# A change to a kernel

A Trainium2 kernel in raw Bass. Each change is traced through the code before it is run; then its result is given, and at the end why.

## The inputs

From the reference program:

~~~python
D_MODEL = 1024
BATCH = 1
SEQ = 256
DEPTH = 2
HEAD_DIM = 64
D_MIX = D_MODEL
RET_HEADS = D_MIX // 4 // HEAD_DIM
RET_W = RET_HEADS * HEAD_DIM
SWA_HEADS = D_MIX // 2 // HEAD_DIM
SWA_KV_HEADS = 2
SWA_GROUP = SWA_HEADS // SWA_KV_HEADS
SWA_W = SWA_HEADS * HEAD_DIM
SWA_KV_W = SWA_KV_HEADS * HEAD_DIM
CONV_CH = D_MIX - RET_W - SWA_W
CONV_GROUPS = 4
CONV_GROUP_DIM = CONV_CH // CONV_GROUPS
CONV_WIDTH = 31
WINDOW = 128
BLOCK = 128
RET_CHUNK = 128
ROPE_THETA = 500000.0
ROPE_DIM = HEAD_DIM // 4
RET_ROPE_THETA = 10000.0
D_FF = 256 * ((8 * D_MODEL // 3 + 255) // 256)
N_EXPERTS = 8
TOP_K = 2
D_FF_EXPERT = 7 * D_MODEL // 2
EPS = 1e-6
NEG_INF = -1e30
N_DENSE = (DEPTH + 1) // 2
N_MOE = DEPTH // 2
D_IN = 4 * RET_W + SWA_W + 2 * SWA_KV_W + 2 * CONV_CH
SPLITS = [RET_W, 2 * RET_W, 3 * RET_W, 4 * RET_W, 4 * RET_W + SWA_W,
          4 * RET_W + SWA_W + SWA_KV_W, 4 * RET_W + SWA_W + 2 * SWA_KV_W]
_drawn_inputs = setup_inputs
def setup_inputs(seed: int = 0) -> dict:
    key = jax.random.key(seed)
    ks = jax.random.split(key, 24)
    f32 = jnp.float32
    def nrm(k, shape, scale):
        return jax.random.normal(k, shape, f32) * scale
    return {
        "x": nrm(ks[0], (BATCH, SEQ, D_MODEL), 1.0),
        "norm_mix_g": 1.0 + nrm(ks[1], (DEPTH, D_MODEL), 0.02),
        "w_in": nrm(ks[2], (DEPTH, D_MODEL, D_IN), D_MODEL ** -0.5),
        "ret_gn_g": 1.0 + nrm(ks[3], (DEPTH, RET_W), 0.02),
        "attn_sinks": nrm(ks[4], (DEPTH, SWA_HEADS), 0.5),
        "conv_dw_w": nrm(ks[5], (DEPTH, CONV_WIDTH, CONV_CH), CONV_WIDTH ** -0.5),
        "conv_dw_b": nrm(ks[6], (DEPTH, CONV_CH), 0.02),
        "conv_ln_g": 1.0 + nrm(ks[7], (DEPTH, CONV_CH), 0.02),
        "conv_ln_b": nrm(ks[8], (DEPTH, CONV_CH), 0.02),
        "conv_pw_w": nrm(ks[9], (DEPTH, CONV_GROUPS, CONV_GROUP_DIM, CONV_GROUP_DIM), CONV_GROUP_DIM ** -0.5),
        "w_out": nrm(ks[10], (DEPTH, D_MIX, D_MODEL), D_MIX ** -0.5),
        "norm_ffn_g": 1.0 + nrm(ks[11], (DEPTH, D_MODEL), 0.02),
        "ffn_w_gate": nrm(ks[12], (N_DENSE, D_MODEL, D_FF), D_MODEL ** -0.5),
        "ffn_w_up": nrm(ks[13], (N_DENSE, D_MODEL, D_FF), D_MODEL ** -0.5),
        "ffn_w_down": nrm(ks[14], (N_DENSE, D_FF, D_MODEL), D_FF ** -0.5),
        "moe_router": nrm(ks[15], (N_MOE, D_MODEL, N_EXPERTS), D_MODEL ** -0.5),
        "moe_w_gate": nrm(ks[16], (N_MOE, N_EXPERTS, D_MODEL, D_FF_EXPERT), D_MODEL ** -0.5),
        "moe_w_up": nrm(ks[17], (N_MOE, N_EXPERTS, D_MODEL, D_FF_EXPERT), D_MODEL ** -0.5),
        "moe_w_down": nrm(ks[18], (N_MOE, N_EXPERTS, D_FF_EXPERT, D_MODEL), D_FF_EXPERT ** -0.5),
        "final_norm_g": 1.0 + nrm(ks[19], (D_MODEL,), 0.02),
    }
def setup_inputs(seed=0):
    import zlib
    import numpy as np
    out = dict(_drawn_inputs(seed))
    spreads = {}
    factors = {'ret_gn_g': 13.156,
     'attn_sinks': 8.801,
     'conv_ln_b': 3.444,
     'final_norm_g': 22.808,
     'conv_dw_b': 2.795,
     'conv_ln_g': 4.72,
     'norm_ffn_g': 3.585}
    for name, (base, spread) in spreads.items():
        noise = np.random.default_rng([zlib.crc32(name.encode()), seed]).standard_normal(out[name].shape)
        drawn = base * np.exp(spread * noise) if base else spread * noise
        out[name] = __import__('jax').numpy.asarray(drawn.astype(out[name].dtype))
    for name, factor in factors.items():
        out[name] = (out[name] * factor).astype(out[name].dtype)
    return out
~~~

## The kernel

This version passes the check below. Parts that the changes do not touch are left out, as marked.

~~~python
from contextlib import ExitStack
import numpy as np
import concourse.bass as bass
from concourse import mybir
F32 = mybir.dt.float32
F32R = mybir.dt.float32r
BF16 = mybir.dt.bfloat16
I32 = mybir.dt.int32
ALU = mybir.AluOpType
ACT = mybir.ActivationFunctionType
AX = mybir.AxisListType.X
P = 128
SEQ, DM = 256, 1024
DEPTH = 2
NT = SEQ // P
KD = DM // P
HD = 64
RH, RW = 4, 256
SH, SG = 8, 4
CC, CW = 256, 31
NC_CH = CC // P
FF = 2816
FE = 3584
NE = 8
EPS = 1e-6
# ... lines 26 to 30 left out
WIN_UNITS, WOUT_UNITS = 9, 4
MIX_UNITS = WIN_UNITS + WOUT_UNITS
FC = FF // 256
EC = FE // 512
FFN_BASE = MIX_UNITS
MIX_BASE = [0, MIX_UNITS + 3 * FC]
MOE_BASE = MIX_BASE[1] + MIX_UNITS
ITEM = 6 * EC
assert ITEM % TURN == 0
WIN_ORDER = [8, 7, 4, 5, 6, 0, 1, 2, 3]
CONST = {}
_at = 0
for _n, _w in (("ident", P), ("mean", P), ("ones", P), ("before", P), ("slot0", P), ("slot1", P),
               ("ret_cos", NT * 32), ("ret_sin", NT * 32), ("swa_cos", NT * 8), ("swa_sin", NT * 8),
               ("decay", RH * 384), ("band", 2 * P), ("rev8", NE), ("idx8", NE)):
    CONST[_n] = (_at, _w)
    _at += _w
NCONST = _at
def shape_constants():
    c = np.zeros((P, NCONST), np.float32)
    def put(name, value):
        a, w = CONST[name]
        c[:, a:a + w] = np.asarray(value, np.float32).reshape(-1, w)
# ... lines 54 to 58 left out
    put("slot0", np.tile(p, (P, 1)))
    put("slot1", np.tile(p + P, (P, 1)))
    for name, theta, half in (("ret", 10000.0, 32), ("swa", 500000.0, 8)):
        inv = (1.0 / (np.float32(theta) ** (np.arange(half, dtype=np.float32) / np.float32(half)))).astype(np.float32)
        ang = np.arange(SEQ, dtype=np.float32)[:, None] * inv[None, :]
        for f, g in (("cos", np.cos), ("sin", np.sin)):
            put(f"{name}_{f}", g(ang).astype(np.float32).reshape(NT, P, half).transpose(1, 0, 2))
# ... lines 66 to 72 stand in the diff
    put("idx8", np.tile(np.arange(NE), (P, 1)))
    return c
def trunk(nc, t_in, out):
    ctx = ExitStack()
    with ctx:
        def sb(name, shape, dt=F32):
            return ctx.enter_context(nc.sbuf_tensor(name, shape, dt))
# ... lines 80 to 91 left out
        t_hi = sb("t_hi", [P, KD, SEQ], F32R)
        t_lo = sb("t_lo", [P, KD, SEQ], F32R)
# ... lines 94 to 97 left out
        work = sb("work", [P, NT * 1792])
# ... lines 99 to 103 left out
        conv = sb("conv", [P, NC_CH, SEQ])
        conv_sq = sb("conv_sq", [P, NC_CH, SEQ])
        conv_rstd = sb("conv_rstd", [P, SEQ])
        pw = sb("pw", [P, NC_CH, P])
        scores = [h[:, :, :].rearrange("p t n -> p (t n)")[:, 0:1536], sb("scores1", [P, 1536])[:, :]]
        ident_bf = sb("ident_bf", [P, P], BF16)
        band_bf = sb("band_bf", [P, 2 * P], BF16)
        probs_t = sb("probs_t", [P, SG, 384])
        sq_t = sb("sq_t", [P, SG, SEQ])
# ... lines 113 to 119 stand in the diff
        small = sb("small", [P, 256])
        table = sb("table", [P, 4], I32)
        h_t = work[:, 0:KD * SEQ].rearrange("p (k n) -> p k n", k=KD)
# ... lines 123 to 132 stand in the diff
            return const[:, a:a + w]
        ident, before, ones, mean = (const_ap(n) for n in ("ident", "before", "ones", "mean"))
        raw_loaded = [sem(f"raw_loaded{i}") for i in range(RAW)]
        hi_done, lo_done, multiplied = sem("hi_done"), sem("lo_done"), sem("multiplied")
        vec_step, act_step, pool_step = sem("vec_step"), sem("act_step"), sem("pool_step")
        const_loaded, router_loaded = sem("const_loaded"), sem("router_loaded")
# ... lines 139 to 142 left out
        x_updated = sem("x_updated")
# ... lines 144 to 146 left out
        stored = sem("stored")
        names = """chan_loaded chan_turned chan_done sinks_loaded pw_loaded pw_zeroed pads_zeroed
            gate_done glu_done z_copied conv_done conv_mean conv_centred conv_squared conv_var conv_var_eps
# ... lines 150 to 156 stand in the diff
        logits_made, top_two, second_exp, chosen, ranked, routed, table_made = (
            sem(n) for n in "logits_made top_two second_exp chosen ranked routed table_made".split())
        picks_made, x_gathered, x_hi, x_lo, g_turned, g_copied, y_copied, scattered, x_final = (
            sem(n) for n in "picks_made x_gathered x_hi x_lo g_turned g_copied y_copied scattered x_final".split())
# ... lines 161 to 163 left out
        def load_unit(sp, c, turn, source, split_dims=None):
            if not (isinstance(turn, int) and c + 6 * turn < RAW):
                sp.wait_ge(lo_done, u_count(c - RAW, turn))
            dst = raw[:, c % RAW, :].rearrange("p (k n) -> p k n", k=source.shape[1])
            sp.dma_start(dst, source).then_inc(raw_loaded[c % RAW], 16)
        def split_hi(act, c, turn):
            act.wait_ge(raw_loaded[c % RAW], 16 * (turn + (c // RAW + 1)))
            if not (isinstance(turn, int) and c + 6 * turn < SPLIT):
                act.wait_ge(multiplied, u_count(c - SPLIT, turn))
            act.activation(w_hi[:, c % SPLIT, :], raw[:, c % RAW, :], ACT.Copy).then_inc(hi_done, 1)
        def split_lo(dve, c, turn):
            dve.wait_ge(hi_done, u_count(c, turn))
            dve.tensor_tensor(w_lo[:, c % SPLIT, :], raw[:, c % RAW, :], w_hi[:, c % SPLIT, :].bitcast(F32),
                              ALU.subtract).then_inc(lo_done, 1)
        def unit(c, k):
            return [w[:, c % SPLIT, :].rearrange("p (k n) -> p k n", k=k) for w in (w_hi, w_lo)]
# ... lines 180 to 186 stand in the diff
        def tokens2(b):
            return b[:, :].rearrange("p (t n) -> p t n", t=2)
        HI_LO = ((0, 0), (0, 1), (1, 0))
        win_v = [t_in["w_in"][l].rearrange("(k p) n -> p k n", p=P) for l in range(DEPTH)]
        wout_v = [t_in["w_out"][l].rearrange("(k p) n -> p k n", p=P) for l in range(DEPTH)]
        fg_v, fu_v = (t_in[n][0].rearrange("(k p) n -> p k n", p=P) for n in ("ffn_w_gate", "ffn_w_up"))
        fd_v = t_in["ffn_w_down"][0].rearrange("(k p) n -> p k n", p=P)
        eg_v, eu_v, ed_v = (t_in[n][0].rearrange("e (k p) n -> p e k n", p=P)
                            for n in ("moe_w_gate", "moe_w_up", "moe_w_down"))
# ... lines 196 to 202 stand in the diff
        def _(sp):
            def load_layer_vectors(l):
                s = S[l]
                if l:
                    sp.wait_ge(S[0]["chan_turned"], 1)
                    sp.wait_ge(S[0]["y_lo_done"], 8)
                sp.dma_start(chan_rows[0:CW, :], t_in["conv_dw_w"][l]).then_inc(s["chan_loaded"], 16)
                for r, n in enumerate(("conv_dw_b", "conv_ln_g", "conv_ln_b", "ret_gn_g")):
                    sp.dma_start(chan_rows[CW + r:CW + r + 1, :], t_in[n][l:l + 1, :]).then_inc(s["chan_loaded"], 16)
                sp.dma_start(sinks[:, :], t_in["attn_sinks"][l:l + 1, :].broadcast_to([P, SH])).then_inc(s["sinks_loaded"], 16)
                sp.wait_ge(s["pw_zeroed"], 1)
                for g in range(4):
                    a = 64 * (g % 2)
                    sp.dma_start(pw[a:a + 64, g // 2, a:a + 64], t_in["conv_pw_w"][l, g]).then_inc(s["pw_loaded"], 16)
            def load_mixer(l, first, last):
# ... lines 218 to 227 stand in the diff
                sp.dma_start(gain_rows[n * KD:(n + 1) * KD, :], g.rearrange("(k p) -> k p", p=P)).then_inc(gain_loaded, 16)
            sp.dma_start(const[:, :], t_in["constants"]).then_inc(const_loaded, 16)
            load_mixer(0, 0, 2)
# ... lines 231 to 235 left out
            with sp.Fori(0, (FC - 1) // 2) as it:
                for j in range(2):
                    a = c + 2 + 3 * j
                    cols = bass.ds(it * 512 + (256 + 256 * j), 256)
                    load_unit(sp, a, it, fg_v[:, :, cols])
                    load_unit(sp, a + 1, it, fd_v[:, bass.ds(it * 4 + 2 * j, 2), :])
                    load_unit(sp, a + 2, it, fu_v[:, :, cols])
            load_unit(sp, c + 3 * FC - 1, 0, fd_v[:, 2 * (FC - 1):2 * FC, :])
            load_layer_vectors(1)
            load_mixer(1, 0, MIX_UNITS)
            sp.wait_ge(S[1]["y_lo_done"], 8)
            sp.dma_start(router, t_in["moe_router"][0].rearrange("(k p) e -> p k e", p=P)).then_inc(router_loaded, 16)
            def load_item(e, turn):
                c = MOE_BASE
                def pair(c, turn, view, chunk, rows):
                    for k in range(2):
                        if rows:
                            source = view[:, e, bass.ds(chunk * 4 + 2 * k, 2), :]
# ... lines 254 to 267 left out
            sp.wait_ge(logits_made, 1)
            sp.dma_start(gain_last, t_in["final_norm_g"].unsqueeze(0).broadcast_to([P, DM])).then_inc(last_gain_loaded, 16)
            sp.wait_ge(table_made, 1)
# ... lines 271 to 275 left out
            for t in range(NT):
                sp.wait_ge(h_normed, 8 + t + 1)
                sp.dma_start(out_v[:, t, :], h[:, t, :]).then_inc(stored, 16)
            sp.wait_ge(stored, 16 * NT)
        @block.gpsimd
        def _(pool):
# ... lines 282 to 286 left out
            def rope(heads, first, half, tab, done):
                view = z[:, :, first:first + heads * HD].rearrange("p t (h d) -> p t h d", d=HD)
# ... lines 289 to 326 left out
            def make_picks(e, n, slots):
# ... lines 328 to 340 left out
                for t in range(NT):
                    pool.tensor_scalar(pick_g[:, t, :], slots, mine[:, t:t + 1], mine[:, 2 + t:3 + t],
                                       ALU.is_equal, ALU.mult).then_inc(picks_made, 1)
# ... lines 344 to 354 left out
        def _(act):
            def sum_squares(t, part, first, width):
                act.activation(h[:, t, first:first + width], x[:, t, first:first + width], ACT.Square,
                               accum_out=squares[:, t, part:part + 1]).then_inc(sq_summed, 1)
            def turn_h(n):
                dst = h_t if n == 3 else t_hi
                for b in range(4):
                    act.wait_ge(h_turned, 4 * n + b + 1)
                    for k in range(2 * b, 2 * b + 2):
                        act.activation(dst[:, k, :], bank[4 + b][:, (k % 2) * 256:(k % 2 + 1) * 256], ACT.Copy,
                                       scale=gain_cols[:, n * KD + k:n * KD + k + 1]).then_inc(t_hi_done, 1)
            def round_y(l, k, src, scale=None):
                for i in range(2):
                    act.activation(t_hi[:, k + i, :], src[:, i * 256:(i + 1) * 256], ACT.Copy,
                                   scale=scale[i] if scale else 1.0).then_inc(S[l]["y_hi_done"], 1)
            def mixer(l):
                s = S[l]
                c = MIX_BASE[l]
                def copy_turned():
                    for b in range(3):
                        act.wait_ge(s["sq_turned"], b + 1)
                        if b < 2:
                            act.activation(sq_t[:, 2 * b:2 * b + 2, :], tokens2(bank[4 + b]),
                                           ACT.Copy).then_inc(s["sqt_copied"], 1)
                        else:
                            act.activation(sk_t[:, :], bank[6][:, 0:256], ACT.Copy).then_inc(s["sqt_copied"], 1)
                def exps(g):
                    act.wait_ge(s["score_max"], g + 1)
                    for i in range(2):
                        for p in range(SG):
                            n = g * 8 + i * 4 + p
                            act.activation(score_view(g, p, i), score_bank(g, p, i), ACT.Exp, scale=HD ** -0.5,
                                           bias=small[:, 32 + n:33 + n],
                                           accum_out=small[:, 48 + n:49 + n]).then_inc(s["probs_made"], 1)
                    act.activation(small[:, 96 + 8 * g:104 + 8 * g], small[:, 112 + 8 * g:120 + 8 * g],
                                   ACT.Exp).then_inc(s["sink_exp"], 1)
                def copy_probs(g):
# ... lines 392 to 398 stand in the diff
                               ACT.Copy).then_inc(s["chan_done"], 1)
                for q in range(WIN_UNITS):
# ... lines 401 to 406 stand in the diff
                    elif q > 1:
                        b = WIN_ORDER[q]
                        dst, src = z[:, :, b * 256:(b + 1) * 256], tokens2(bank[q % 2])
                        if b in (4, 5):
# ... lines 411 to 448 stand in the diff
            act.wait_ge(gain_turned, 1)
            act.activation(gain_cols[:, :], bank[2][:, 0:4 * KD], ACT.Copy).then_inc(gain_done, 1)
            act.wait_ge(gain_done, 1)
            split_hi(act, 0, 0)
# ... lines 453 to 456 left out
            def act_gate(c, turn, m):
                act.wait_ge(multiplied, u_count(c, turn))
# ... lines 459 to 461 left out
            def round_ffn(m):
                act.wait_ge(hid_made, m + 1)
                act.activation(act_hi[:, :], hid[:, :], ACT.Copy).then_inc(hid_hi, 1)
# ... lines 465 to 478 left out
            for t in range(NT):
                for i in range(2):
                    act.wait_ge(x_updated, 4 + 2 * t + i + 1)
# ... lines 482 to 493 left out
            def round_hid(m):
                act.wait_ge(hid_turned, m + 1)
                act.activation(act_hi[:, :], bank[2][:, :], ACT.Copy).then_inc(hid_hi, 1)
# ... lines 497 to 547 left out
        def _(dve):
# ... lines 549 to 553 left out
            def norm(n):
# ... lines 555 to 559 left out
                dve.tensor_scalar(small[:, 2:4].unsqueeze(2), total, 1.0 / DM, EPS, ALU.mult, ALU.add).then_inc(ms_done, 1)
# ... lines 561 to 569 left out
            def turn_h(n):
                for b in range(4):
                    dve.wait_ge(t_hi_done, KD * n + 2 * b + 2)
# ... lines 573 to 577 left out
            def rest_y(l, k, src, n, scale=None):
                for i in range(2):
                    dve.wait_ge(S[l]["y_hi_done"], n + 2)
                    o, a, b = t_lo[:, k + i, :], src[:, i * 256:(i + 1) * 256], t_hi[:, k + i, :].bitcast(F32)
                    if scale:
                        ins = dve.scalar_tensor_tensor(out=o, in0=a, scalar=scale[i], in1=b, op0=ALU.mult, op1=ALU.subtract)
                    else:
                        ins = dve.tensor_tensor(o, a, b, ALU.subtract)
                    ins.then_inc(S[l]["y_lo_done"], 1)
            def mixer(l):
                s = S[l]
                c = MIX_BASE[l]
                taps = [(k, i) for k in range(CW) for i in range(NC_CH)]
                def tap(k, i):
                    v, w = glu[:, i, k:k + SEQ], chan[:, i, k:k + 1]
                    if k == 0:
                        ins = dve.tensor_scalar(conv[:, i, :], v, w, chan[:, i, CW:CW + 1], ALU.mult, ALU.add)
                    else:
                        dve.wait_ge(s["conv_done"], (k - 1) * NC_CH + i + 1)
# ... lines 597 to 602 stand in the diff
                    top = small[:, 176 + 8 * g:184 + 8 * g]
                    for k, v in enumerate((a, b)):
                        link(dve.tensor_reduce(top[:, 4 + 2 * k:6 + 2 * k], tokens2(v), AX, ALU.max))
                    link(dve.tensor_reduce(top[:, 0:4], last[:, :].rearrange("p (h n) -> p h n", h=SG), AX, ALU.max))
                    own = sinks[:, g * SG:(g + 1) * SG].unsqueeze(1).broadcast_to([P, 2, SG])
                    dve.wait_ge(s["sinks_loaded"], 16)
                    top = top.rearrange("p (i h) -> p i h", i=2)
                    link(dve.scalar_tensor_tensor(out=top, in0=top, scalar=HD ** -0.5, in1=own, op0=ALU.mult, op1=ALU.max))
                    neg = small[:, 32 + 8 * g:40 + 8 * g].rearrange("p (i h) -> p i h", i=2)
                    link(dve.tensor_scalar(neg, top, -1.0, None, ALU.mult))
                    dve.tensor_tensor(small[:, 112 + 8 * g:120 + 8 * g].rearrange("p (i h) -> p i h", i=2), own,
                                      neg, ALU.add).then_inc(s["score_max"], 1)
                def scale_probs(g):
                    dve.wait_ge(s["probs_made"], 8 * g + 8)
                    dve.wait_ge(s["sink_exp"], g + 1)
                    r = small[:, 160 + 8 * g:168 + 8 * g]
                    link(dve.tensor_tensor(r, small[:, 48 + 8 * g:56 + 8 * g], small[:, 96 + 8 * g:104 + 8 * g], ALU.add))
                    link(dve.reciprocal(r, r))
                    for i in range(2):
                        v = (scores[g][:, 0:1024] if i else scores[g][:, 1024:1536]).rearrange("p (h n) -> p h n", h=SG)
                        dve.tensor_tensor(v, v, r[:, 4 * i:4 * i + 4].unsqueeze(2).broadcast_to([P, SG, v.shape[2]]),
                                          ALU.mult).then_inc(s["probs_scaled"], 1)
                for q in range(WIN_UNITS):
                    split_lo(dve, c + q + 2, 0)
                    if q == 1:
                        dve.wait_ge(s["gate_done"], 1)
                        dve.wait_ge(multiplied, c + 2)
                        dve.wait_ge(S[0]["pads_zeroed"], 1)
# ... lines 631 to 665 stand in the diff
                link(dve.tensor_reduce(mu, o, AX, ALU.add))
                link(dve.tensor_scalar(mu, mu, 1.0 / HD, None, ALU.mult))
                link(dve.tensor_tensor(ret_o[:, :, :], o, wide(mu), ALU.subtract))
                square = rope_a[:, :].rearrange("p (g d) -> p g d", d=HD)
                link(dve.tensor_tensor(square, ret_o[:, :, :], ret_o[:, :, :], ALU.mult))
                link(dve.tensor_reduce(var, square, AX, ALU.add))
                dve.tensor_scalar(rstd, var, 1.0 / HD, EPS, ALU.mult, ALU.add).then_inc(s["ret_var"], 1)
                dve.wait_ge(s["ret_std"], 1)
                link(dve.tensor_tensor(ret_o[:, :, :], ret_o[:, :, :], wide(rstd), ALU.mult))
# ... lines 675 to 687 stand in the diff
            turn_h(0)
            split_lo(dve, 1, 0)
            mixer(0)
            norm(1)
            turn_h(1)
            def make_hid(c, turn, m, up):
                dve.wait_ge(multiplied, u_count(c, turn))
# ... lines 695 to 698 left out
                dve.tensor_tensor(hid[:, :], gact[:, :], up[:, :], ALU.mult).then_inc(hid_made, 1)
# ... lines 700 to 716 left out
            dve.wait_ge(multiplied, c + 3 * FC)
            dve.wait_ge(x_updated, 4)
            for t in range(NT):
                for i in range(2):
                    v = x[:, t, i * 512:(i + 1) * 512]
                    dve.tensor_tensor(v, v, bank[4 + 2 * t + i][:, :], ALU.add).then_inc(x_updated, 1)
# ... lines 723 to 837 left out
        def _(pe):
# ... lines 839 to 853 left out
            def rows_by_weights(dst, c, turn):
                w = unit(c, KD)
                for t in range(NT):
                    for k in range(KD):
                        for a, b in HI_LO:
                            ins = pe.matmul(dst[:, t * 256:(t + 1) * 256], (t_hi, t_lo)[a][:, k, t * P:(t + 1) * P],
                                            w[b][:, k, :], start=(k == 0 and (a, b) == (0, 0)),
                                            stop=(k == KD - 1 and (a, b) == (1, 0)))
                ins.then_inc(multiplied, 1)
            def weights_by_rows(dst, c, turn, arrived=None):
# ... lines 864 to 872 left out
                ins.then_inc(multiplied, 1)
            def mixer(l):
# ... lines 875 to 901 left out
                                ins.then_inc(s["score_made"], 1)
                def turn_probs(g):
                    pe.wait_ge(s["probs_scaled"], 2 * g + 2)
# ... lines 905 to 929 stand in the diff
                        pe.wait_ge(s["gate_done"], 1)
                    elif q == 3:
                        pe.wait_ge(s["glu_done"], 1)
                    elif q > 3:
                        pe.wait_ge(s["z_copied"], q - 3)
# ... lines 935 to 940 left out
                    if q == 5:
                        turn_attention()
                    elif q == 6:
# ... lines 944 to 981 stand in the diff
                    for t in range(NT):
# ... lines 983 to 994 stand in the diff
            turn_rows(0)
            turn_channels(0)
            mixer(0)
# ... lines 998 to 1002 left out
            def ffn_down(c, turn, m, last=False):
                pe.wait_ge(lo_done, u_count(c, turn))
# ... lines 1005 to 1013 left out
                ins.then_inc(multiplied, 1)
            pe.wait_ge(lo_done, c + 1)
# ... lines 1016 to 1018 left out
            pe.wait_ge(lo_done, c + 2)
            weights_by_rows(bank[2], c + 1, 0)
            with pe.Fori(0, (FC - 1) // 2) as it:
                for j in range(2):
                    a, m = c + 2 + 3 * j, it * 2 + (1 + j)
                    pe.wait_ge(lo_done, u_count(a, it))
# ... lines 1025 to 1027 left out
                    pe.wait_ge(lo_done, u_count(a + 2, it))
# ... lines 1029 to 1035 left out
            pe.wait_ge(router_loaded, 16)
            for k in range(KD):
                pe.wait_ge(t_hi_done, 3 * KD + k + 1)
# ... lines 1039 to 1147 left out
def kernel(**inputs):
# ... lines 1149 to 1153 left out
    t_in = {n[3:]: nc.dram_tensor(n, a.shape, mybir.dt.from_np(a.dtype), kind="ExternalInput").ap()
# ... lines 1155 to 1158 left out
~~~

## The check

Each version is built for the chip and then run in the instruction-level simulator with its race detector on. The run must end, and the outputs must be finite and agree with the reference within bounds. A version can fail by a data race, a semaphore race, a deadlock, NaN or inf, wrong values, a read of memory that it has not written, or a refusal by the build. The simulator fills memory that was never written with NaN and refuses most reads of bytes that still belong to an earlier tile.

## Change 1, to the kernel above

~~~diff
--- before.py
+++ after.py
@@ -66,7 +66,8 @@
     lg = np.log(1.0 - 2.0 ** (-5.0 - np.arange(RH)))
     rel = np.arange(SEQ)[None, :] - p[:, None]
     near = np.where(rel[None] >= 0, np.exp(np.maximum(rel, 0)[None] * lg[:, None, None]), 0.0) * HD ** -0.5
-    put("decay", np.concatenate([near, near[:, :, :P]], 2).transpose(1, 0, 2))
+    near = near.transpose(1, 0, 2)
+    put("decay", np.concatenate([near.reshape(P, -1), near[:, :, :P].reshape(P, -1)], 1))
     i, j = p[:, None], p[None, :]
     put("band", np.concatenate([np.where(j > i, 0.0, NEG), np.where(j <= i, 0.0, NEG)], 1) * HD ** 0.5)
     put("rev8", np.tile(NE - np.arange(NE), (P, 1)))
@@ -113,7 +114,7 @@
         sk_t = sb("sk_t", [P, SEQ])
         rq_t = sb("rq_t", [P, 2, SEQ])
         rk_t = sb("rk_t", [P, 2, SEQ])
-        ret_s = sb("ret_s", [P, RH, 384])
+        ret_s = sb("ret_s", [P, RH * 384])
         ret_o = sb("ret_o", [P, NT * RH, HD])
         rope_a = sb("rope_a", [P, 512])
         rope_b = sb("rope_b", [P, 512])
@@ -123,10 +124,10 @@
         y_exp = work[:, 0:DM]
         gain_last = work[:, DM:2 * DM]
         router = work[:, 2560:2560 + KD * NE].rearrange("p (k e) -> p k e", k=KD)
-        pick = ret_s[:, 0, 0:256].rearrange("p (t n) -> p t n", t=NT)
-        pick_g = ret_s[:, 1, 0:256].rearrange("p (t n) -> p t n", t=NT)
-        pick_gt = ret_s[:, 2, 0:256]
-        mine = ret_s[:, 3, 0:4]
+        pick = ret_s[:, 0:256].rearrange("p (t n) -> p t n", t=NT)
+        pick_g = ret_s[:, 256:512].rearrange("p (t n) -> p t n", t=NT)
+        pick_gt = ret_s[:, 512:768]
+        mine = ret_s[:, 768:772]
         bank = [ctx.enter_context(nc.psum_tensor(f"bank{i}", [P, 512], F32)) for i in range(8)]
         def const_ap(name):
             a, w = CONST[name]
@@ -150,7 +151,7 @@
             conv_std conv_scaled conv_act conv_mixed swa_roped ret_roped sq_turned sqt_copied score_made
             score_max probs_made sink_exp probs_scaled probs_turned probs_copied attended rq_turned
             rqt_copied ret_scored ret_decayed ret_attended ret_gate ret_var ret_std ret_normed ret_turned
-            y_hi_done y_lo_done""".split()
+            y_hi_done y_lo_done out_made far_taps""".split()
         S = [{n: sem(f"{n}_{l}") for n in names} for l in range(DEPTH)]
         gate_acted, hid_made, hid_hi, hid_lo = sem("gate_acted"), sem("hid_made"), sem("hid_hi"), sem("hid_lo")
         hid_turned = sem("hid_turned")
@@ -180,7 +181,11 @@
         def score_view(g, p, i):
             return scores[g][:, p * 256:(p + 1) * 256] if i else scores[g][:, 1024 + p * P:1024 + (p + 1) * P]
         SCORE_BANKS = ([4, 5, 6], [7, 2, 3])
-        RET_BANKS = (5, 6, 2, 3)
+        PROB_BANKS = ([4, 5, 6], [7, 0, 1])
+        RET_BANKS = (5, 2, 3)
+        ATTENDED = (4, 6)
+        OUT_BANKS = (0, 1, 4, 6)
+        OUT_ORDER = (1, 2, 3, 0)
         def score_bank(g, p, i):
             a, b, c = SCORE_BANKS[g]
             return bank[(a, b)[p // 2]][:, (p % 2) * 256:(p % 2 + 1) * 256] if i else bank[c][:, p * P:(p + 1) * P]
@@ -196,7 +201,7 @@
         x_v = t_in["x"][0].rearrange("(t p) n -> p t n", p=P)
         out_v = out[0].rearrange("(t p) n -> p t n", p=P)
         gains = [t_in[n][l] for l in range(DEPTH) for n in ("norm_mix_g", "norm_ffn_g")]
-        PARTS = [1, WOUT_UNITS, 2, WOUT_UNITS, 1]
+        PARTS = [1, 2, 2, 2, 1]
         SUMMED = [NT * sum(PARTS[:n + 1]) for n in range(5)]
         block = ctx.enter_context(nc.Block())
         @block.sync
@@ -218,10 +223,11 @@
                 c = MIX_BASE[l]
                 for q in range(first, last):
                     if q < WIN_UNITS:
-                        view, b = win_v[l], WIN_ORDER[q]
+                        b = WIN_ORDER[q]
+                        load_unit(sp, c + q, 0, win_v[l][:, :, b * 256:(b + 1) * 256])
                     else:
-                        view, b = wout_v[l], q - WIN_UNITS
-                    load_unit(sp, c + q, 0, view[:, :, b * 256:(b + 1) * 256])
+                        b = OUT_ORDER[q - WIN_UNITS]
+                        load_unit(sp, c + q, 0, wout_v[l][:, 2 * b:2 * b + 2, :])
             for t in range(NT):
                 sp.dma_start(x[:, t, :], x_v[:, t, :]).then_inc(x_loaded[t], 16)
             for n, g in enumerate(gains):
@@ -392,7 +398,7 @@
                     for b in range(3):
                         act.wait_ge(s["probs_turned"], 3 * g + b + 1)
                         act.activation(probs_t[:, :, b * P:(b + 1) * P],
-                                       bank[SCORE_BANKS[g][b]][:, :].rearrange("p (h n) -> p h n", h=SG),
+                                       bank[PROB_BANKS[g][b]][:, :].rearrange("p (h n) -> p h n", h=SG),
                                        ACT.Copy).then_inc(s["probs_copied"], 1)
                 act.wait_ge(s["chan_turned"], 1)
                 act.activation(chan[:, :, 0:35], bank[3][:, 0:72].rearrange("p (c n) -> p c n", c=2)[:, :, 0:35],
@@ -401,6 +407,8 @@
                     split_hi(act, c + q + 2, 0)
                     if q == 6:
                         copy_turned()
+                    elif q > 6:
+                        exps(q - 7)
                     act.wait_ge(multiplied, c + q + 1)
                     if q == 0:
                         act.activation(gact[:, :], bank[0][:, :], ACT.Sigmoid).then_inc(s["gate_done"], 1)
@@ -411,38 +419,36 @@
                             dst = z[:, :, 1024:1536].rearrange("p t (h g d) -> p t h g d", g=2, d=HD)[:, :, :, b - 4, :]
                             src = src.rearrange("p t (h d) -> p t h d", d=HD)
                         act.activation(dst, src, ACT.Copy).then_inc(s["z_copied"], 1)
-                    if q == 7:
-                        exps(0)
                 split_hi(act, c + WIN_UNITS + 2, 0)
                 copy_probs(0)
-                exps(1)
-                act.wait_ge(s["attended"], 1)
-                round_y(l, 2, bank[4])
                 for b in range(2):
                     act.wait_ge(s["rq_turned"], b + 1)
-                    act.activation((rq_t, rk_t)[b][:, :, :], tokens2(bank[5 + b]), ACT.Copy).then_inc(s["rqt_copied"], 1)
+                    act.activation((rq_t, rk_t)[b][:, :, :], tokens2(bank[2 + b]), ACT.Copy).then_inc(s["rqt_copied"], 1)
+                for g in range(2):
+                    act.wait_ge(s["attended"], g + 1)
+                    if g == 0:
+                        copy_probs(1)
+                    round_y(l, 2 + 2 * g, bank[ATTENDED[g]])
                 act.wait_ge(s["conv_centred"], 1)
                 act.activation(conv_sq[:, :, :], conv[:, :, :], ACT.Square).then_inc(s["conv_squared"], 1)
-                copy_probs(1)
-                act.wait_ge(s["attended"], 2)
-                round_y(l, 4, bank[7])
                 act.wait_ge(s["conv_var_eps"], 1)
                 act.activation(conv_rstd[:, :], conv_rstd[:, :], ACT.Sqrt).then_inc(s["conv_std"], 1)
                 act.activation(tokens2(gact), z[:, :, 768:1024], ACT.Silu).then_inc(s["ret_gate"], 1)
+                split_hi(act, c + WIN_UNITS + 3, 0)
                 act.wait_ge(s["conv_scaled"], 1)
                 for i in range(NC_CH):
                     act.activation(conv_sq[:, i, :], conv[:, i, :], ACT.Silu, bias=chan[:, i, CW + 2:CW + 3],
                                    scale=chan[:, i, CW + 1:CW + 2]).then_inc(s["conv_act"], 1)
                 act.wait_ge(s["conv_mixed"], 1)
-                round_y(l, 6, bank[1])
+                round_y(l, 6, bank[3])
                 act.wait_ge(s["ret_turned"], 1)
+                split_hi(act, c + WIN_UNITS + 4, 0)
                 round_y(l, 0, bank[5], [chan[:, i, CW + 3:CW + 4] for i in range(2)])
-                for q in range(WOUT_UNITS):
-                    if q:
-                        split_hi(act, c + WIN_UNITS + q + 2, 0)
-                    act.wait_ge(x_updated, 8 * l + q + 1)
-                    for t in range(NT):
-                        sum_squares(t, q, q * 256, 256)
+                split_hi(act, c + WIN_UNITS + 5, 0)
+                for t in range(NT):
+                    for i in range(2):
+                        act.wait_ge(x_updated, 8 * l + 2 * t + i + 1)
+                        sum_squares(t, i, i * 512, 512)
             for t in range(NT):
                 act.wait_ge(x_loaded[t], 16)
                 sum_squares(t, 0, 0, DM)
@@ -597,6 +603,9 @@
                         ins = dve.scalar_tensor_tensor(out=conv[:, i, :], in0=v, scalar=w, in1=conv[:, i, :],
                                                        op0=ALU.mult, op1=ALU.add)
                     ins.then_inc(s["conv_done"], 1)
+                def some_taps(n):
+                    for _ in range(min(n, len(taps))):
+                        tap(*taps.pop(0))
                 def score_max(g):
                     a, b, last = (bank[k] for k in SCORE_BANKS[g])
                     dve.wait_ge(s["score_made"], 3 * g + 3)
@@ -631,35 +640,36 @@
                         dve.tensor_tensor(glu[:, :, CW - 1:], tokens2(bank[1]), tokens2(gact), ALU.mult).then_inc(s["glu_done"], 1)
                         dve.wait_ge(s["glu_done"], 1)
                         dve.wait_ge(s["chan_done"], 1)
-                    if q >= 7:
-                        score_max(q - 7)
-                    for _ in range((0, 8, 8, 8, 8, 8, 8, 4, 4)[q]):
-                        tap(*taps.pop(0))
-                while taps:
-                    tap(*taps.pop(0))
+                    if q == 7:
+                        score_max(0)
+                        score_max(1)
+                    some_taps((0, 4, 7, 7, 7, 7, 7, 2, 6)[q])
                 scale_probs(0)
+                scale_probs(1)
                 split_lo(dve, c + WIN_UNITS + 2, 0)
+                some_taps(6)
+                rest_y(l, 2, bank[ATTENDED[0]], 0)
+                for i, b in enumerate(RET_BANKS):
+                    dve.wait_ge(s["ret_scored"], i + 1)
+                    dve.tensor_tensor(ret_s[:, i * 512:(i + 1) * 512], bank[b][:, :],
+                                      const_ap("decay")[:, i * 512:(i + 1) * 512], ALU.mult).then_inc(s["ret_decayed"], 1)
+                rest_y(l, 4, bank[ATTENDED[1]], 2)
+                some_taps(62)
                 dve.wait_ge(s["conv_mean"], 1)
                 dve.wait_ge(s["conv_done"], CW * NC_CH)
-                dve.tensor_tensor(conv[:, :, :], conv[:, :, :], bank[0][:, 0:256].unsqueeze(1).broadcast_to([P, 2, 256]),
+                dve.tensor_tensor(conv[:, :, :], conv[:, :, :], bank[7][:, 0:256].unsqueeze(1).broadcast_to([P, 2, 256]),
                                   ALU.subtract).then_inc(s["conv_centred"], 1)
-                scale_probs(1)
-                rest_y(l, 2, bank[4], 0)
                 dve.wait_ge(s["conv_var"], 1)
-                dve.tensor_scalar(conv_rstd[:, :], bank[0][:, 256:512], EPS, None, ALU.add).then_inc(s["conv_var_eps"], 1)
-                rest_y(l, 4, bank[7], 2)
+                dve.tensor_scalar(conv_rstd[:, :], bank[7][:, 256:512], EPS, None, ALU.add).then_inc(s["conv_var_eps"], 1)
                 dve.wait_ge(s["conv_std"], 1)
                 link(dve.reciprocal(conv_rstd[:, :], conv_rstd[:, :]))
                 dve.wait_ge(s["conv_centred"], 1)
                 dve.tensor_tensor(conv[:, :, :], conv[:, :, :], conv_rstd[:, :].unsqueeze(1).broadcast_to([P, 2, 256]),
                                   ALU.mult).then_inc(s["conv_scaled"], 1)
-                decay = const_ap("decay").rearrange("p (h n) -> p h n", h=RH)
-                for i, b in enumerate(RET_BANKS):
-                    dve.wait_ge(s["ret_scored"], i + 1)
-                    dve.tensor_tensor(ret_s[:, i, :], bank[b][:, 0:384], decay[:, i, :], ALU.mult).then_inc(s["ret_decayed"], 1)
-                rest_y(l, 6, bank[1], 4)
+                split_lo(dve, c + WIN_UNITS + 3, 0)
+                rest_y(l, 6, bank[3], 4)
                 dve.wait_ge(s["ret_attended"], 1)
-                o = bank[6][:, :].rearrange("p (g d) -> p g d", d=HD)
+                o = bank[2][:, :].rearrange("p (g d) -> p g d", d=HD)
                 mu, var, rstd = (small[:, a:a + 8] for a in (128, 144, 136))
                 def wide(v):
                     return v.unsqueeze(2).broadcast_to([P, NT * RH, HD])
@@ -675,13 +685,16 @@
                 dve.wait_ge(s["ret_gate"], 1)
                 dve.tensor_tensor(ret_o[:, :, :], ret_o[:, :, :], gact[:, :].rearrange("p (g d) -> p g d", d=HD),
                                   ALU.mult).then_inc(s["ret_normed"], 1)
+                split_lo(dve, c + WIN_UNITS + 4, 0)
                 rest_y(l, 0, bank[5], 6, [chan[:, i, CW + 3:CW + 4] for i in range(2)])
-                for q in range(WOUT_UNITS):
-                    if q:
-                        split_lo(dve, c + WIN_UNITS + q + 2, 0)
-                    dve.wait_ge(multiplied, c + WIN_UNITS + q + 1)
-                    v = x[:, :, q * 256:(q + 1) * 256]
-                    dve.tensor_tensor(v, v, tokens2(bank[q % 2]), ALU.add).then_inc(x_updated, 1)
+                split_lo(dve, c + WIN_UNITS + 5, 0)
+                for n, b in enumerate(OUT_BANKS):
+                    if n < 3:
+                        dve.wait_ge(s["out_made"], n + 1)
+                    else:
+                        dve.wait_ge(multiplied, c + MIX_UNITS)
+                    v = x[:, n // 2, (n % 2) * 512:(n % 2 + 1) * 512]
+                    dve.tensor_tensor(v, v, bank[b][:, :], ALU.add).then_inc(x_updated, 1)
             norm(0)
             split_lo(dve, 0, 0)
             dve.wait_ge(gain_done, 1)
@@ -905,25 +918,42 @@
                     for b in range(3):
                         for p in range(SG):
                             v = score_view(g, p, 0) if b == 0 else score_view(g, p, 1)[:, (b - 1) * P:b * P]
-                            ins = pe.transpose(bank[SCORE_BANKS[g][b]][:, p * P:(p + 1) * P], v, ident)
+                            ins = pe.transpose(bank[PROB_BANKS[g][b]][:, p * P:(p + 1) * P], v, ident)
                         ins.then_inc(s["probs_turned"], 1)
                 def attend(g):
                     pe.wait_ge(s["probs_copied"], 3 * g + 3)
                     v = z[:, :, 1664 + g * HD:1664 + (g + 1) * HD]
                     for p in range(SG):
-                        o = bank[SCORE_BANKS[g][0]][64 * (p % 2):64 * (p % 2) + 64, (p // 2) * 256:(p // 2 + 1) * 256]
+                        o = bank[ATTENDED[g]][64 * (p % 2):64 * (p % 2) + 64, (p // 2) * 256:(p // 2 + 1) * 256]
                         pe.matmul(o, v[:, 0, :], probs_t[:, p, 0:256], start=True, stop=False)
                         ins = pe.matmul(o[:, P:], v[:, 1, :], probs_t[:, p, 256:384], start=False, stop=True)
                     ins.then_inc(s["attended"], 1)
                 def turn_retention():
                     pe.wait_ge(s["ret_roped"], 2)
+                    pe.wait_ge(s["probs_made"], 16)
                     for b in range(2):
                         for k in range(2):
                             for t in range(NT):
                                 f = b * 256 + k * P
-                                ins = pe.transpose(bank[5 + b][:, k * 256 + t * P:k * 256 + (t + 1) * P], z[:, t, f:f + P],
+                                ins = pe.transpose(bank[2 + b][:, k * 256 + t * P:k * 256 + (t + 1) * P], z[:, t, f:f + P],
                                                    ident)
                         ins.then_inc(s["rq_turned"], 1)
+                def project(q):
+                    pe.wait_ge(lo_done, c + WIN_UNITS + q + 1)
+                    pe.wait_ge(s["y_lo_done"], max(4, 2 * q + 2))
+                    w = unit(c + WIN_UNITS + q, 2)
+                    for n, b in enumerate(OUT_BANKS):
+                        t, i = n // 2, n % 2
+                        for f in range(2):
+                            k = 2 * OUT_ORDER[q] + f
+                            for u, v in HI_LO:
+                                ins = pe.matmul(bank[b][:, :], (t_hi, t_lo)[u][:, k, t * P:(t + 1) * P],
+                                                w[v][:, f, i * 512:(i + 1) * 512], start=(q == 0 and f == 0 and (u, v) == (0, 0)),
+                                                stop=(q == 3 and f == 1 and (u, v) == (1, 0)), skip_group_check=True)
+                        if n == 3:
+                            ins.then_inc(multiplied, 1)
+                        elif q == 3:
+                            ins.then_inc(s["out_made"], 1)
                 for q in range(WIN_UNITS):
                     pe.wait_ge(lo_done, c + q + 1)
                     if q == 2:
@@ -944,38 +974,46 @@
                         score(0)
                         score(1)
                 turn_probs(0)
+                turn_retention()
+                pe.wait_ge(s["z_copied"], 7)
+                turn_probs(1)
+                attend(0)
+                pe.wait_ge(s["rqt_copied"], 2)
+                for b in range(3):
+                    for p in ((0, 1), (2, 3), (0, 1, 2, 3))[b]:
+                        q, k = (v[64 * (p % 2):64 * (p % 2) + 64, p // 2, :] for v in (rq_t, rk_t))
+                        if b < 2:
+                            o, k = bank[RET_BANKS[b]][:, (p % 2) * 256:(p % 2 + 1) * 256], k[:, 0:P]
+                        else:
+                            o, k, q = bank[RET_BANKS[2]][:, p * P:(p + 1) * P], k[:, P:], q[:, P:]
+                        ins = pe.matmul(o, k, q, start=True, stop=True)
+                    ins.then_inc(s["ret_scored"], 1)
+                attend(1)
+                pe.wait_ge(s["ret_decayed"], 3)
+                for t in range(NT):
+                    for i in range(RH):
+                        o = bank[2][:, (t * RH + i) * HD:(t * RH + i + 1) * HD]
+                        v = z[:, :, 512 + i * HD:512 + (i + 1) * HD]
+                        ins = pe.matmul(o, ret_s[:, i * 256 + t * P:i * 256 + (t + 1) * P], v[:, 0, :], start=True,
+                                        stop=(t == 0))
+                        if t:
+                            ins = pe.matmul(o, ret_s[:, 1024 + i * P:1024 + (i + 1) * P], v[:, 1, :], start=False, stop=True)
+                ins.then_inc(s["ret_attended"], 1)
+                project(0)
                 pe.wait_ge(s["conv_done"], CW * NC_CH)
-                pe.wait_ge(s["z_copied"], 7)
                 for i in range(NC_CH):
-                    ins = pe.matmul(bank[0][:, 0:256], mean, conv[:, i, :], start=(i == 0), stop=(i == 1))
+                    ins = pe.matmul(bank[7][:, 0:256], mean, conv[:, i, :], start=(i == 0), stop=(i == 1))
                 ins.then_inc(s["conv_mean"], 1)
-                attend(0)
-                turn_retention()
+                project(1)
                 pe.wait_ge(s["conv_squared"], 1)
                 for i in range(NC_CH):
-                    ins = pe.matmul(bank[0][:, 256:512], mean, conv_sq[:, i, :], start=(i == 0), stop=(i == 1))
+                    ins = pe.matmul(bank[7][:, 256:512], mean, conv_sq[:, i, :], start=(i == 0), stop=(i == 1))
                 ins.then_inc(s["conv_var"], 1)
-                turn_probs(1)
-                attend(1)
-                pe.wait_ge(s["rqt_copied"], 2)
-                for i, b in enumerate(RET_BANKS):
-                    q, k = (v[64 * (i % 2):64 * (i % 2) + 64, i // 2, :] for v in (rq_t, rk_t))
-                    pe.matmul(bank[b][:, 0:256], k[:, 0:P], q, start=True, stop=True)
-                    pe.matmul(bank[b][:, 256:384], k[:, P:], q[:, P:], start=True, stop=True).then_inc(s["ret_scored"], 1)
                 pe.wait_ge(s["conv_act"], 2)
                 pe.wait_ge(s["pw_loaded"], 16 * 4)
                 for i in range(NC_CH):
-                    ins = pe.matmul(bank[1][:, i * 256:(i + 1) * 256], pw[:, i, :], conv_sq[:, i, :], start=True, stop=True)
+                    ins = pe.matmul(bank[3][:, i * 256:(i + 1) * 256], pw[:, i, :], conv_sq[:, i, :], start=True, stop=True)
                 ins.then_inc(s["conv_mixed"], 1)
-                pe.wait_ge(s["ret_decayed"], RH)
-                for t in range(NT):
-                    for i in range(RH):
-                        o = bank[6][:, (t * RH + i) * HD:(t * RH + i + 1) * HD]
-                        v = z[:, :, 512 + i * HD:512 + (i + 1) * HD]
-                        ins = pe.matmul(o, ret_s[:, i, t * P:(t + 1) * P], v[:, 0, :], start=True, stop=(t == 0))
-                        if t:
-                            ins = pe.matmul(o, ret_s[:, i, 256:384], v[:, 1, :], start=False, stop=True)
-                ins.then_inc(s["ret_attended"], 1)
                 pe.wait_ge(s["ret_normed"], 1)
                 flat = ret_o[:, :, :].rearrange("p g d -> p (g d)")
                 for k in range(2):
@@ -983,12 +1021,8 @@
                         ins = pe.transpose(bank[5][:, k * 256 + t * P:k * 256 + (t + 1) * P],
                                            flat[:, t * 256 + k * P:t * 256 + (k + 1) * P], ident)
                 ins.then_inc(s["ret_turned"], 1)
-                pe.wait_ge(s["y_lo_done"], 8)
-                for q in range(WOUT_UNITS):
-                    pe.wait_ge(lo_done, c + WIN_UNITS + q + 1)
-                    if q >= 2:
-                        pe.wait_ge(x_updated, 8 * l + q - 1)
-                    rows_by_weights(bank[q % 2], c + WIN_UNITS + q, 0)
+                project(2)
+                project(3)
             pe.wait_ge(const_loaded, 16)
             pe.wait_ge(gain_loaded, 16 * 4)
             pe.transpose(bank[2][:, 0:4 * KD], gain_rows[:, :], ident[0:4 * KD, 0:4 * KD]).then_inc(gain_turned, 1)
~~~

### Trace

1. Hunks in order.
- Decay constants: from [P, RH, 384] to flat, 1024 columns of key block 0, then 512 of block 1.
- `ret_s` becomes `[P, RH * 384]`; `pick`, `pick_g`, `pick_gt` and `mine` move to 0:256, 256:512, 512:768 and 768:772.
- Semaphores `out_made`, `far_taps` are added per layer.
- New bank tables: `PROB_BANKS`, `RET_BANKS = (5, 2, 3)`, `ATTENDED = (4, 6)`, `OUT_BANKS`, `OUT_ORDER`.
- `PARTS` becomes `[1, 2, 2, 2, 1]`.
- `w_out` is loaded by row pairs in the order 1, 2, 3, 0.
- ACT: exps at q=7 and 8, copies and rounding reordered, splits c+12 to c+14 moved, two 512-wide square sums per token tile.
- DVE: both maxima at q=7, taps respread, mean/variance in bank 7, output sums from four banks.
- PE: new order, and `project(q)` accumulates into banks 0, 1, 4, 6.

2. Layout. `near` becomes [P, 4, 256]; head i starts at i*256, and block 1 at 1024+i*128. Score banks give p=0,1 to columns 0:512, p=2,3 to 512:1024 and all four heads to 1024:1536. The reads are `ret_s[:, i * 256 + t * P...]` and `ret_s[:, 1024 + i * P...]`. These match, ending at 1536. The pick views are disjoint and fit. Block 1 uses `near[:, :, :P]`, relative distance 0..127 minus p, as before.

3. Does the q loop lock up? PE q=6 produces scores after ACT's `copy_turned`. DVE q=7 first runs `split_lo` of c+9, whose `split_hi` ACT issues before `exps(0)`; then both maxima. `exps(0)` waits score_max 1, `exps(1)` waits 2. PE q=8 needs z_copied 5, from ACT's q=6 copy, ahead of `exps(0)`. DVE q=8 needs hi of c+10, issued ahead of `exps(1)`. Nothing circular here.

4. Bank reuse, first part. `turn_probs(0)` writes 4, 5, 6 after probs_scaled 2, which follows probs_made 8. `turn_retention` writes 2 and 3, read by `exps(1)` until probs_made 16; the added `pe.wait_ge(s["probs_made"], 16)` covers that. `turn_probs(1)` writes 7, 0, 1: z_copied 7 counts q=2..8, so banks 0 and 1 are free, and probs_scaled 4 frees bank 7. Those writes are ordered.

5. Is `probs_t` overwritten early? ACT's `copy_probs(1)` follows `act.wait_ge(s["attended"], g + 1)` with g=0, so `attend(0)` has read it. `attend(0)` writes bank 4 after probs_copied 3. `attend(1)` writes bank 6 after probs_copied 6. Its start=True clears one bank's quadrants, but each p finishes its two matmuls before the next start there.

6. Retention scores. Bank 5 was copied (probs_copied 3), banks 2 and 3 were copied (rqt_copied 2). Can the heads share a bank? p=0 uses operand partitions 0..63 and p=1 uses 64..127, both writing bank 5 on all quadrants; bank 2 has p=2,3 and bank 3 has all four. The Trainium skill's PSUM page says different row tiles may not access one bank together and that on silicon this can raise PSUM_COLLISION. In the old code each head had its own bank. The printed order is one PE queue, and the tensor engine page states that matmuls start and complete in program order, yet that does not exclude overlap of row tiles. Columns are disjoint and each matmul is complete in itself, so values do not depend on accumulation across heads. This is a real silicon hazard; whether the check's detector treats two PE matmuls as a conflict is not settled by the printed lines. It stays open.

7. `ret_attended` writes bank 2 after ret_decayed 3, so DVE has read banks 5, 2, 3. DVE's decay waits ret_scored 1, 2, 3 per bank, so it reads a bank only after its last matmul. Each (t, i) group starts and ends before the next starts.

8. `project(0)`: y_lo_done 4 implies `rest_y` for k=2..5, which itself waits for y_hi_done 2 and 4, so neither ACT nor DVE still reads banks 4 and 6. Banks 0, 1, 7 were released by probs_copied 6. q=0 reads k=2,3; q=1 reads 4,5 with count 4; q=2 reads 6,7 with count 6; q=3 reads 0,1 with count 8. `rest_y` order is 2, 4, 6, 0, so the counts name the right rows. Weights follow the same `OUT_ORDER`; `unit(..., 2)` is [P, 2, 1024], and a 512-column slice fills one bank.

9. Does anything clear the open accumulation? Between projects PE writes bank 7 (mean, variance), bank 3 (mixed) and bank 5 (turned). Banks 0, 1, 4, 6 are untouched, and start is true only for q=0, f=0, first hi/lo pair. The partial sums survive.

10. Bank 7: the variance matmul waits conv_squared, which follows conv_centred, DVE's read of 0:256. Bank 3 is rewritten after ret_decayed 3. Bank 5's transpose waits ret_normed, later than the decay read. Bank 2 has no further writer in the mixer. Each pair has its wait.

11. Taps: 0+4+7*5+2+6 = 47, then 6 gives 53, and `some_taps(62)` is bounded by `len(taps)` and issues 9. The total is 62, what PE waits for. DVE reaches them after `rest_y(l, 4...)`, which needs attended 2, reached by PE before any conv_done wait.

12. Weight splits. SPLIT is on a left-out line; try 3. Hi of c+12 waits multiplied c+10, `project(0)`; c+13 waits `project(1)`; c+14 waits `project(2)`, whose y_lo_done 6 comes from DVE before its c+13 split and `rest_y(0)`. With 2, each waits one project later: c+12 needs `project(1)`, c+13 needs `project(2)` and c+14 needs `project(3)`. Lo of c+12 precedes `project(3)`. DVE and ACT place splits in matching order.

13. ACT/DVE handshake: conv_var_eps, conv_std, ret_gate, conv_scaled and conv_act come in order. DVE's lo of c+12 follows conv_scaled, and ACT's hi of it precedes the conv_scaled wait. ret_std's increment is on left-out lines.

14. Output: out_made 1, 2, 3 mark banks 0, 1, 4 at q=3; n=3 uses multiplied c+13. x slices are t=n//2, half n%2, matching the matmuls. x_updated rises 4 per mixer, and ACT waits 8l+1..4, with `PARTS` 2. The body of `norm` is left out; the FFN already used two parts.

15. `t_hi` rows: the first `round_y` follows attended 1, after all input matmuls. Rows 0,1 are written after projects 0 and 1, while `project(2)` may read rows 6,7. Layer 0's next `turn_h` follows x_updated 4. Semaphore names reach 46 per layer, 92 for both layers.

16. Weighing: waits, counts, accumulation and layout all close on printed lines. The riskiest new access is the shared-bank retention scoring of step 6, possible as a bank conflict (B) but unproven for the check. For bank reuse the closing lines include the probs_made 16 wait and y_lo_done `max(4, 2 * q + 2)`. The forecast is a pass, with that reservation.

Verdict before the run: it passes the check (chance of passing: 70 in 100).

### Result

The version failed with a data race.

~~~text
PsumBankConflict: PSUM bank conflict (core 0): PE WRITE(bank5) and the earlier PE WRITE(bank5) both use PSUM bank 5, partitions 0-31, and nothing orders them: the earlier instruction is PE instruction #534 and engine PE is only synchronized with PE instructions through #513. PSUM collision: two Tensor Engine matmuls from different row tiles (stationary operands at SBUF partitions 0 and 64, tiling mode 64x128) write the same PSUM bank quadrant (partitions 0-127 and 0-127) without ordering. The PE array runs different row tiles of one tiling mode concurrently; on trn2 this is NRT error 1004 (PSUM_COLLISION) at 4 or more fp32 columns per matmul and silently wrong sums at 1-2 columns.
Prior Instruction I-3198 :  PE Matmult wait:S[rqt_copied_0]>=2 out=[dt.float32@bank5_set:[[512, 128], [1, 256]]] in=[dt.float32@rq_t_set:[[512, 64], [1, 256]], dt.float32@rk_t_set:[[512, 64], [1, 128]]] start_tensor_calc=True stop_tensor_calc=True tile_size=(64, 128) tile_position=(0, 0) 
Current Instruction I-3199 :  PE Matmult out=[dt.float32@bank5_set+256:[[512, 128], [1, 256]]] in=[dt.float32@rq_t_set+32768:[[512, 64], [1, 256]], dt.float32@rk_t_set+32768:[[512, 64], [1, 128]]] start_tensor_calc=True stop_tensor_calc=True tile_size=(64, 128) tile_position=(64, 0)  update:S[ret_scored_0]++1
~~~

## Trying a fix

Step 6 already found this: I-3198 and I-3199 are heads 0 and 1 of bank 5, row tiles 0 and 64, with no wait between. Banks 2 and 3 repeat it. The repair tried here uses one completion wait per bank; splitting three full banks by parity would need four.

~~~diff
--- before.py
+++ after.py
@@ -152,5 +152,5 @@
             score_max probs_made sink_exp probs_scaled probs_turned probs_copied attended rq_turned
             rqt_copied ret_scored ret_decayed ret_attended ret_gate ret_var ret_std ret_normed ret_turned
-            y_hi_done y_lo_done out_made far_taps""".split()
+            y_hi_done y_lo_done out_made ret_tiled""".split()
         S = [{n: sem(f"{n}_{l}") for n in names} for l in range(DEPTH)]
         gate_acted, hid_made, hid_hi, hid_lo = sem("gate_acted"), sem("hid_made"), sem("hid_hi"), sem("hid_lo")
@@ -981,5 +981,7 @@
                 pe.wait_ge(s["rqt_copied"], 2)
                 for b in range(3):
-                    for p in ((0, 1), (2, 3), (0, 1, 2, 3))[b]:
+                    for p in ((0, 1), (2, 3), (0, 2, 1, 3))[b]:
+                        if p == (1, 3, 1)[b]:
+                            pe.wait_ge(s["ret_tiled"], b + 1)
                         q, k = (v[64 * (p % 2):64 * (p % 2) + 64, p // 2, :] for v in (rq_t, rk_t))
                         if b < 2:
@@ -988,4 +990,6 @@
                             o, k, q = bank[RET_BANKS[2]][:, p * P:(p + 1) * P], k[:, P:], q[:, P:]
                         ins = pe.matmul(o, k, q, start=True, stop=True)
+                        if p == (0, 2, 2)[b]:
+                            ins.then_inc(s["ret_tiled"], 1)
                     ins.then_inc(s["ret_scored"], 1)
                 attend(1)
~~~

Each bank's last even head raises `ret_tiled`, and its first odd head waits for 1, 2 or 3, so no bank takes both row tiles unordered. Heads 0 and 2, then 1 and 3, share a row tile in bank 3. The unused name `far_taps` gives way, so the semaphore total is unchanged. Each increment follows the previous wait. The remaining risk is a later fault that the early stop hid, perhaps around `norm`, whose body is left out. Chance of passing: 80 in 100.

The patched version deadlocked.

~~~text
DeadlockException: Deadlock detected!
simulate(): machine quiescent with 60 timeline(s) still parked — deadlock:
  core 0 I-1078: parked on SemWait { wait: SyncWait { sync_type: semaphore, id: 105, ant_name: Some("raw_loaded5"), wait_mode: sem_ge_imm, wait_value: Some(160), wait_reg: None }, receive_overhead_ns: 4 }
  core 0 I-191: parked on SemWait { wait: SyncWait { sync_type: semaphore, id: 220, ant_name: Some("y_lo_done_1"), wait_mode: sem_ge_imm, wait_value: Some(8), wait_reg: None }, receive_overhead_ns: 0 }
  core 0 I-2130: parked on SemWait { wait: SyncWait { sync_type: semaphore, id: 106, ant_name: Some("hi_done"), wait_mode: sem_ge_imm, wait_value: Some(60), wait_reg: None }, receive_overhead_ns: 7 }
  core 0 I-2132: parked on DeviceAcquire { device: Engine { engine: DVE, component: WAIT_STAGE }, role: OTHER, parts: DeviceParts { mask: 65535, mode: 0 } }
[cut]
~~~

### A second try, on top of the first

The bank conflict is gone, and a deadlock that it hid now shows. `MIX_BASE[1]` is 13 + 33 = 46, so `c + WIN_UNITS + 4` is 59, which is `MOE_BASE`: the first expert unit, not a `w_out` unit as step 12 treats it. The message fits: `hi_done` 60 is unit 59, and `raw_loaded5` at 160 is likely its slot, with `RAW` 6. SP waits `y_lo_done_1` 8 before it loads the router and then, likely, unit 59. The change put that unit's `split_hi` before `round_y(l, 0...)` and its `split_lo` before `rest_y(l, 0...)`, which supplies counts 7 and 8. The old code split it only after PE had waited for 8. With SP's order and `router`'s place left as they are, both splits have to follow the last pair; moving SP's wait alone instead would endanger `router`, which lies in `work`. The message is cut.

~~~diff
--- before.py
+++ after.py
@@ -443,6 +443,6 @@
                 round_y(l, 6, bank[3])
                 act.wait_ge(s["ret_turned"], 1)
+                round_y(l, 0, bank[5], [chan[:, i, CW + 3:CW + 4] for i in range(2)])
                 split_hi(act, c + WIN_UNITS + 4, 0)
-                round_y(l, 0, bank[5], [chan[:, i, CW + 3:CW + 4] for i in range(2)])
                 split_hi(act, c + WIN_UNITS + 5, 0)
                 for t in range(NT):
@@ -686,6 +686,6 @@
                 dve.tensor_tensor(ret_o[:, :, :], ret_o[:, :, :], gact[:, :].rearrange("p (g d) -> p g d", d=HD),
                                   ALU.mult).then_inc(s["ret_normed"], 1)
+                rest_y(l, 0, bank[5], 6, [chan[:, i, CW + 3:CW + 4] for i in range(2)])
                 split_lo(dve, c + WIN_UNITS + 4, 0)
-                rest_y(l, 0, bank[5], 6, [chan[:, i, CW + 3:CW + 4] for i in range(2)])
                 split_lo(dve, c + WIN_UNITS + 5, 0)
                 for n, b in enumerate(OUT_BANKS):
~~~

ACT then rounds rows 0 and 1 and DVE subtracts them without needing unit 59, so `y_lo_done_1` reaches 8 and SP loads on. Units c+13 and c+14 are split afterwards in the same order on both engines, and PE's `project(3)` needs neither, only unit c+12 and the count 8. The output sums follow without a cycle. What remains is an untested tail in layer 1: expert loads on left-out lines, and the values. Chance of passing: 86 in 100.

The patched version passed the check.

The run confirms that the conflict and the deadlock are gone; the patched version was not run on a chip. The patch cures both faults and keeps the three-bank layout. The first try's "one completion wait per bank" fits this layout with its matmuls issued bank by bank, not every repair: with heads 0 and 2 in one of banks 5 and 2 and heads 1 and 3 in the other, and the decay columns and `ret_s` slices moved to match, one wait in bank 3 is enough. The lines that set `RAW` and load unit 59 are left out, but slot 5 with count 160 in `split_hi` fits unit 59 only if `RAW` is 6.

## Why change 1 failed

The deciding rule is in the Trainium skill's PSUM page: TensorE writes from different row tiles may not use one bank and quadrant together, and software must order them. Disjoint columns do not help, and neither does the one PE queue. The old kernel gave each head its own bank.

The second fault has its own rule: an engine may not wait for data whose load waits for that engine's later work. The old splits of the next phase's units came after the full `y_lo_done` count.

A chip would be harmed by the first fault: 256 fp32 columns exceed the measured threshold of 4, giving error 1004 (this kernel on a chip: not run).

The trace in hindsight. Step 6 reached the right pair of writes and the right rule, then left it with "It stays open", and step 16 called it "unproven for the check" and forecast a pass. The check lists a data race as a failure and runs a race detector, and the printed slices show two row tiles in one bank with no wait between: nothing further was needed. Step 6's remark that "values do not depend on accumulation across heads" answers another question, since the fault is simultaneous access.

Step 12 missed the second fault. It compared the splits with `multiplied` and with each other, but not with the loads. `MIX_UNITS` is 13, so a mixer ends at c+12, and `sp.wait_ge(S[1]["y_lo_done"], 8)` stands printed after `load_mixer(1, 0, MIX_UNITS)`. That was enough to ask whether the split of c+13 could precede count 8. No such wait is printed for layer 0 before its next units, and the second run got past that layer. Step 16's claim that the waits "all close on printed lines" is therefore false as well.

Step 10's "Each pair has its wait" holds for the reuses it lists, not for the writes inside a retention group. The recounts of 62 taps and 46 semaphores per layer stand.

To carry over. When a change packs matmul outputs that had separate PSUM banks into one, compare the start partitions of the stationary operands of successive writes. Different row tiles of one tiling mode in one bank and quadrant need a wait or an explicit drain between them, even with disjoint columns on the one PE queue. When a change moves a prefetch step earlier, follow its unit number back to the load and to every wait the loader passes first.
